# A change to a kernel

A Trainium2 kernel in raw Bass. Each change is traced through the code before it is run; then its result is given, and at the end why.

## The inputs

From the reference program:

~~~python
D_MODEL = 1024
BATCH = 1
SEQ = 256
DEPTH = 2
CTX_LEN = 256
GRID_W = 64
CONV_DIM = 512
CONV_K = 31
NA_HEADS = 8
HEAD_DIM = 64
NA_DIM = NA_HEADS * HEAD_DIM
NA_KH_MAX = 8
NA_KW = 16
ROPE_THETA = 10000.0
FFN_DIM = 2816
FFN_CONV_K = 3
N_BRANCH = 2
EPS = 1e-6
GLU_END = 2 * CONV_DIM
QKV_END = GLU_END + 3 * NA_DIM
IN_DIM = QKV_END + N_BRANCH * D_MODEL
N_MIXERS = 2
SB_HEADS = 16
SB_HEAD_DIM = D_MODEL // SB_HEADS
Q_BLOCK = 128
D_RNN = (D_MODEL * 5) // 4
LRU_BLOCKS = 10
LRU_BLOCK_W = D_RNN // LRU_BLOCKS
CONV_W = 4
LRU_C = 8.0
D_FF = ((8 * D_MODEL // 3 + 127) // 128) * 128
N_SUB = 3
MACARON_W = 0.5
N_SB_LAYERS = (DEPTH + 1) // 2
N_LRU_LAYERS = DEPTH // 2
_drawn_inputs = setup_inputs
def setup_inputs(seed=0):
    out = dict(first_inputs(seed))
    for name, value in second_inputs(seed + 1).items():
        if name != "x":
            out[name + "_2"] = value
    return out
def setup_inputs(seed=0):
    import zlib
    import numpy as np
    out = dict(_drawn_inputs(seed))
    spreads = {}
    factors = {'norm1_g': 8.0,
     'conv_dw_b': 6.096,
     'conv_ln_g': 8.0,
     'conv_ln_b': 8.0,
     'na_rpb': 8.0,
     'norm2_g': 5.443,
     'ffn_dw_b': 4.849,
     'lru_b_r_2': 7.524,
     'lru_b_i_2': 3.331,
     'final_norm_g_2': 2.803}
    for name, (base, spread) in spreads.items():
        noise = np.random.default_rng([zlib.crc32(name.encode()), seed]).standard_normal(out[name].shape)
        drawn = base * np.exp(spread * noise) if base else spread * noise
        out[name] = jnp.asarray(drawn.astype(out[name].dtype))
    for name, factor in factors.items():
        out[name] = (out[name] * factor).astype(out[name].dtype)
    return out
~~~

## The kernel

This version passes the check below. Parts that the changes do not touch are left out, as marked.

~~~python
from contextlib import ExitStack
from dataclasses import dataclass
import numpy as np
import concourse.bass as bass
from concourse import mybir
P = 128
D = 1024
T = 256
DC = D // P
GRID_W = 64
CONV_C, CONV_K = 4, 31
PAD = CONV_K // 2
UW = T + 2 * PAD + 2
HD = 64
NA_H, NA_C = 8, 4
SB_H = 16
FC = 22
FA = 12
RC = 10
LIN = (("x", 0), ("g", 0), ("x", 1), ("x", 2), ("x", 3), ("x", 4), ("g", 1), ("g", 2), ("g", 3), ("g", 4))
LIN_OPEN = {3: (0, 1), 4: (2,), 5: (3,), 6: (4,)}
LRU_PARTS = (range(0, 6), range(6, RC))
SLAB = 16 * P
CONV_PIECES = [0, 6, 10, 14] + [8, 8, 8, 6, 6, 6] + [2, 3, 3] * 2 + [3, 3, 3] * 4
CONV_AT = np.cumsum([0] + CONV_PIECES).tolist()
def conv_taps():
    taps, done, turn = [], [0] * CONV_C, list(range(CONV_C))
    for k, n in enumerate(CONV_PIECES):
        for _ in range(n):
            j = next(c for c in turn if c <= k and done[c] < CONV_K)
            turn.remove(j)
            turn.append(j)
            taps.append((done[j], j))
            done[j] += 1
    assert done == [CONV_K] * CONV_C
    return taps
CONV_TAPS = conv_taps()
LN_AT = 6
HALF = SLAB // 2
EPS = 1e-6
N_MOD_A, N_MOD_B = 6 * D // 256, 9 * D // 256
N_MOD = 2 * N_MOD_A + 2 * N_MOD_B
N_FIRST = 8
N_TWO = 16
FIRST = (0, 4, 1, 5, 2, 6, 3, 7)
N_PE = 22
N_BOTH = N_MOD_A + 8
SERIES = 10
WARM_MM = 14
Y_PARTS = (slice(0, 3), slice(3, 6), slice(6, DC))
TB = T + 2
SB_P = SB_H // 2
# ... lines 53 to 58 stand in the diff
ACT = mybir.ActivationFunctionType
RADD = bass.bass_isa.ReduceOp.add
AXX = mybir.AxisListType.X
NOTHING_LEFT = (N_FIRST,)
AHEAD = N_FIRST + (N_TWO - N_FIRST) // 2 - 1
def param_columns():
    at, n = {}, 0
    sizes = []
    for l in range(2):
        sizes += [(f"b_ada{l}", 48), (f"norm1{l}", 8), (f"norm2{l}", 8), (f"conv_w{l}", CONV_C * CONV_K),
                  (f"conv_b{l}", 4), (f"ln_g{l}", 4), (f"ln_b{l}", 4), (f"ffn_w{l}", 3 * 44), (f"ffn_b{l}", 44),
                  (f"mod_b{l}", 72), (f"norm_b{l}", 24)]
    sizes += [("final_a", 8), ("final_b", 8), ("lru_w", 40), ("lru_b", 10), ("lru_br", 10), ("lru_bi", 10),
              ("lru_lam", 10)]
    for name, k in sizes:
        at[name] = (n, k)
        n += k
    return at, n
PCOL, NPARAM = param_columns()
TCOL = {"ident": (0, 128), "ones": (128, 128), "ntri": (256, 128), "nones": (384, 128), "cos": (512, 256),
        "sin": (768, 256)}
NTAB = 1024
NMASK = 768
@dataclass
class Stage:
    kind: str
    src: tuple
    width: tuple
    bodies: int
    kc: int = 8
    arg: object = None
    mods: int = 0
    mods_from: int = 0
    mods_to: int = 0
    mods_last: int = 0
    turn_end: bool = False
    g0: int = 0
    l0: int = 0
    native: bool = False
    prev: object = None
    m0: int = 0
# ... lines 100 to 112 left out
def build(nc, a):
# ... lines 114 to 118 left out
    def norm(x, kind, l, v, need, dest="h", twice=False, fold=True):
        plan.append(("norm", dict(x=x, kind=kind, l=l, v=v, need=need, dest=dest, twice=twice, folds=fold, spread=False)))
    def attention(l, x):
        early = l == 0 and x == "ctx"
        mods = 2 * early
# ... lines 124 to 134 left out
        stage("out", a[f"w_out{l}"], SLAB, 2, mods=int(early), turn_end=early,
              arg=dict(x=x, kind="a", l=l, v=2, need=l * N_MOD_A + 12))
    def ffn_joint():
        part0 = None
        for part, (j0, n) in enumerate(((0, FA), (FA, FC - FA))):
            stage("upa", a["w_up0"], SLAB, n // 2, mods=1 + part, arg=dict(l=0), joint=True, j0=j0)
            stage("down", a[f"w_down0{part}"], n * P, 4, kc=n, mods=2, mods_last=3 if part else 4, joint=True, part0=part0,
                  arg=dict(x="ctx", kind="a", l=0, v=5, need=N_MOD_A, part=part))
            part0 = plan[-1][1]
    def ffn_a(l, x):
        norm(x, "a", l, 3, l * N_MOD_A + 20)
        stage("upa", a[f"w_up{l}"], SLAB, FC // 2, mods=1, mods_from=1, arg=dict(l=l))
        for part in range(2):
            stage("down", a[f"w_down{l}{part}"], (FA, FC - FA)[part] * P, 4, kc=(FA, FC - FA)[part], mods=int(part == 0),
                  arg=dict(x=x, kind="a", l=l, v=5, need=(l + 1) * N_MOD_A, part=part))
    def ffn_b(l, f, sub, mods=0, down=(0, 0), twice=False):
        base = 2 * N_MOD_A + l * N_MOD_B + 12 * sub
        norm("x", "b", l, 3 * sub, base + 8, twice=twice)
        stage("upb", a[f"w_gu{l}{f}"], SLAB, FC // 2, mods=1, mods_from=1, mods_to=mods)
        for part in range(2):
            stage("down", a[f"w_dn{l}{f}{part}"], (FA, FC - FA)[part] * P, 4, kc=(FA, FC - FA)[part],
                  mods=down[part], arg=dict(x="x", kind="b", l=l, v=3 * sub + 2, need=base + 12, part=part, half=True,
# ... lines 157 to 163 left out
    norm("ctx", "a", 1, 0, N_MOD_A + 8, dest="c")
    stage("q", a["w_k1"], SLAB, 1, arg=dict(dst="kc", rope=False, scale=1.0, conv=None))
    stage("v", a["w_v1"], SLAB, 1, arg=dict(dst="vc", conv=None, heads=NA_H))
    norm("x", "a", 1, 0, N_MOD_A + 8)
# ... lines 168 to 170 left out
    norm("x", "b", 0, 3, 2 * N_MOD_A + 20)
# ... lines 172 to 175 left out
    stage("out", a["w_sbo"], SLAB, 2, arg=dict(x="x", kind="b", l=0, v=5, need=2 * N_MOD_A + 24))
    ffn_b(0, 1, 2, 0, (1, 0))
    ffn_b(1, 0, 0, 0, (1, 0))
    norm("x", "b", 1, 3, 2 * N_MOD_A + N_MOD_B + 20)
    stage("lin", a["w_lin"], SLAB, RC // 2)
    plan.append(("lru", {}))
    stage("down", a["w_lout"], RC * P, 4, kc=RC,
          arg=dict(x="x", kind="b", l=1, v=5, need=2 * N_MOD_A + N_MOD_B + 24, part=2))
# ... lines 184 to 193 left out
    of_kind, seen, before, n_h, n_bias, had_x = {}, {}, None, 0, 0, False
    for what, s in plan:
        if what == "slabs":
            s.g0, s.l0, s.m0, s.e0, s.x0 = g, n_split, m, of_kind.get(s.kind, 0), xn
            n_split += 0 if s.native else 2 * s.bodies
            if s.mods == 1:
                s.mods_to = s.mods_to or s.bodies
                m += s.mods_to - s.mods_from
# ... lines 202 to 222 left out
        else:
# ... lines 224 to 227 left out
            if what == "norm":
# ... lines 229 to 237 left out
                s["row"] = 4 * (s["dest"] == "c")
# ... lines 239 to 243 left out
                elif s["spread"]:
                    waiting = s
                elif s["i"] and not s["fused"]:
# ... lines 247 to 267 left out
    assert m == N_MOD, m
    norms = [s for what, s in plan if what == "norm"]
    for what, s in plan:
        if what == "slabs" and s.norm_i is not None and norms[s.norm_i]["fold"]:
            assert norms[s.norm_i]["need"] <= s.m0, (s.kind, s.m0)
# ... lines 273 to 277 left out
    with ExitStack() as ctx:
        def sb(name, shape, dt=F32):
            return ctx.enter_context(nc.sbuf_tensor(name, shape, dt))
        def sem(name):
            return ctx.enter_context(nc.semaphore(name))
# ... lines 283 to 289 left out
        arena = sb("arena", [P, 11392])
# ... lines 291 to 295 left out
        modraw = sb("modraw", [P, 2, D])
        cact = sb("cact", [P, 2, D])
        ccol = sb("ccol", [P, DC, 32])
        modrow = sb("modrow", [P, 2, T])
        modcol = sb("modcol", [P, 2, 2 * N_MOD])
# ... lines 301 to 314 left out
        dst = {"q": view(0, NA_C, T), "k": view(1024, NA_C, T), "kc": view(3072, NA_C, T),
               "v": view(2048, 2, 512), "vc": view(4096, 2, 512),
               "sbq": view(0, DC, T), "sbk": view(2048, DC, T), "sbv": view(4096, 2, D)}
# ... lines 318 to 338 left out
        mod_spare = view(3072, 2, D)
# ... lines 340 to 349 left out
        mod_first = [e_plain[:, e, DC * k:DC * (k + 1), :].rearrange("p a b -> p (a b)")
                     .rearrange("p (c k) -> p c k", c=2) for e in range(2) for k in range(2)] \
            + [view(3072 + 2 * D * k, 2, D) for k in range(4)]
        mod_next = view(free0 + 2048, 2, D)
# ... lines 354 to 373 left out
            return std_c[:] if n["i"] == 2 else nrm[:, 3, :]
        def ups(s, j):
            return scr_joint if s.joint else scr
        def both(z):
            return z.rearrange("p (v t) -> p v t", v=2)
        def e_joint_part(e, c):
            return e_joint[:, e, c, :, :].rearrange("p v t -> p (v t)")
        def updated_at(s, k, v):
            if not s.joint:
                return s.x0 + k + 1
            if s.arg["part"] == 1 and isinstance(k, int) and k >= DC - 2:
                return s.x0 + 2 * (DC - 2) + 2 * (v == "x") + k - (DC - 2) + 1
            return s.x0 + 2 * k + 1 + (v == "x")
        def ctx_first(s, b):
            return s.joint and s.kind == "down" and s.arg["part"] == 1 and isinstance(b, int) and b == s.bodies - 1
        pb = [ctx.enter_context(nc.psum_tensor(f"bank_pair{k}", [P, 2, 512], F32)) for k in range(2)]
        ps_t = ctx.enter_context(nc.psum_tensor("ps_t", [P, 2, 512], F32))
        ps_o = ctx.enter_context(nc.psum_tensor("ps_o", [P, 2, 512], F32))
        ps_gate, ps_s = pb
        ps_row, ps_turn = [ps_o[:, k, 0:T] for k in range(2)], ps_t[:, 1, 0:T]
        def lane(m):
            return m % 2 if isinstance(m, int) and m < N_FIRST else 0
        def behind(m):
            return 1 if isinstance(m, int) and m < N_FIRST else 0
        def pcol(name, k=0, n=1):
            at = PCOL[name][0] + k
            return par[:, at:at + n]
        def pview(name, k):
            at, n = PCOL[name]
            return par[:, at:at + n].rearrange("p (c k) -> p c k", k=k)
        def table(name):
            at, n = TCOL[name]
            return tab[:, at:at + n]
        raw_in = [[sem(f"raw_in{p}{f}") for f in range(2)] for p in range(2)]
        hi_ready, lo_ready = sem("hi_ready"), sem("lo_ready")
        half_done = sem("half_done")
        ctx_done = sem("ctx_done")
        setup_in = [sem(f"setup_in{k}") for k in range(4)]
# ... lines 412 to 418 stand in the diff
        updated = sem("updated")
        sq_ready, sq_added, sum_ready, log_ready, std_ready = (
            sem(k) for k in ("sq_ready", "sq_added", "sum_ready", "log_ready", "std_ready"))
        norm_ready, hn_hi, hn_lo, hn_plain = sem("norm_ready"), sem("hn_hi"), sem("hn_lo"), sem("hn_plain")
        cols_ready, hp_hi, hp_lo, fix_mul, fix_add = (sem(k) for k in ("cols_ready", "hp_hi", "hp_lo", "fix_mul", "fix_add"))
        sq2_ready, sq2_added, sum2_ready, log2_ready, std2_ready = (
            sem(k) for k in ("sq2_ready", "sq2_added", "sum2_ready", "log2_ready", "std2_ready"))
        norm_out, x_gained = sem("norm_out"), sem("x_gained")
        glu_sig, glu_mul = sem("glu_sig"), sem("glu_mul")
        q_copied, r_copied, q_roped, v_copied = (sem(k) for k in ("q_copied", "r_copied", "q_roped", "v_copied"))
        conv_tap = sem("conv_tap")
        ln_sum, ln_centred, ln_sq, ln_var, ln_ms, ln_std = (sem(f"ln_{k}") for k in
                                                            ("sum", "centred", "sq", "var", "ms", "std"))
        ln_scaled, ln_hi, ln_lo = sem("ln_scaled"), sem("ln_hi"), sem("ln_lo")
        bias_in = [sem("bias_in0"), sem("bias_in1")]
        att_s, att_sum, att_cc, att_max, att_exp, att_inv, att_norm = (sem(f"att_{k}") for k in ("s", "sum", "cc", "max", "exp", "inv",
                                                                                           "norm"))
        att_t, att_tc, att_o, att_hi, att_lo = (sem(f"att_{k}") for k in ("t", "tc", "o", "hi", "lo"))
        gate_copied = sem("gate_copied")
        gm_sig, gm_mul, gm_sum, gm_hi, gm_lo = (sem(f"gm_{k}") for k in ("sig", "mul", "sum", "hi", "lo"))
        up_lin, up_tap, up_silu, up_mul, up_hi, up_lo = (sem(f"up_{k}") for k in
                                                         ("lin", "tap", "silu", "mul", "hi", "lo"))
        upb_side, upb_sum, upb_silu, upb_mul, upb_hi, upb_lo = (sem(f"upb_{k}") for k in
                                                                ("side", "sum", "silu", "mul", "hi", "lo"))
        st_z, st_zm, st_ln, st_sp, st_r, st_v, st_w, st_o, st_hi, st_lo = (
            sem(f"st_{k}") for k in ("z", "zm", "ln", "sp", "r", "v", "w", "o", "hi", "lo"))
        lin_lin, lin_tap, lin_gate = (sem(f"lin_{k}") for k in ("lin", "tap", "gate"))
        lg_in, lru_mm, lru_gates, lru_exp, lru_sq, lru_root, lru_gelu, lru_y, lru_hi, lru_lo = (
            sem(f"lru_{k}") for k in ("lg_in", "mm", "gates", "exp", "sq", "root", "gelu", "y", "hi", "lo"))
        stored, ccol_set, tab_in, warm_set = sem("stored"), sem("ccol_set"), sem("tab_in"), sem("warm_set")
        block = ctx.enter_context(nc.Block())
        def sweep(eng, s, body):
            n = s.bodies
            if s.fold is not None and n > 3 and s.kind != "lin":
                for b in range(2):
                    body(b, b == 0, False)
                with eng.Fori(2, n - 1) as b:
                    body(b, False, False)
                body(n - 1, False, True)
            elif n <= 3 or s.kind == "lin" or s.ahead is not None or s.kind == "down" and (
                    s.arg.get("scaled") or s.joint or s.m0 < 2 * N_MOD_A < s.m0 + s.mods * n):
                for b in range(n):
                    body(b, b == 0, b == n - 1)
            else:
                body(0, True, False)
                with eng.Fori(1, n - 1) as b:
# ... lines 465 to 489 left out
        def last_turn(s, b, p):
            q = s.prev
            if q is not None and q.turn_end and isinstance(b, int) and (b, p) == (0, 0):
                return q.m0 + q.mods * q.bodies - 1
# ... lines 494 to 523 left out
                load_first(k)
            load(first, 0, 1)
            sp.dma_start(tab[:, 2 * P:NTAB], a["tables"][:, 2 * P:NTAB]).then_inc(tab_in, 16)
            for what, s in plan:
                if what == "norm" and s["twice"]:
                    sp.wait_ge(att_max, NA_H * n_attn)
                    sp.dma_start(masks, a["masks"]).then_inc(masks_in, 16)
                if what != "slabs":
                    continue
                def body(b, is_first, last, s=s):
                    for p in range(2):
                        if not (s is first and is_first):
                            load(s, b, p)
                    if s.kind == "lin" and is_first:
                        sp.dma_start(w_lg, a["w_lg"].rearrange("p (k q m) -> p k q m", k=RC, q=2)).then_inc(lg_in, 16)
                sweep(sp, s, body)
            for f, ks in enumerate(Y_PARTS):
                sp.wait_ge(norm_out, f + 1)
                sp.dma_start(a["y"][:, ks, :], nsq[:, ks, :]).then_inc(stored, 16)
            sp.wait_ge(stored, 16 * len(Y_PARTS))
        @block.gpsimd
        def _(pool):
            def load_mod(m, c, freed, used):
                pool.wait_ge(freed, used)
                nc.gpsimd.dma_start(modraw[:, c, :], a["w_mod"][m, :, D * c:D * (c + 1)]).then_inc(mod_in[c], 16)
            nc.gpsimd.memset(ccol[:], 0.0).then_inc(ccol_set, 1)
            for c in range(2):
                load_mod(N_FIRST, c, first_in[N_FIRST - 1], 16)
            nc.gpsimd.dma_start(res["x"][:], a["x"]).then_inc(setup_in[3], 16)
            nc.gpsimd.dma_start(cact[:].rearrange("p v d -> p (v d)"), a["vectors"][:, 0:2 * D]).then_inc(vec_in[1], 16)
            for m in range(N_FIRST + 1, N_TWO, 2):
                for c in range(2):
                    pool.wait_ge(mod_mm, 2 * N_FIRST if m == N_FIRST + 1 else 2 * m - 3 + c)
                    nc.gpsimd.dma_start(mod_next[:, c, :], a["w_mod"][m, :, D * c:D * (c + 1)])\
                        .then_inc(mod_next_in[c], 16)
                for c in range(2):
                    load_mod(m + 1, c, mod_mm, 2 * m - 1 + c)
            with pool.Fori(N_TWO + 1, N_PE) as m:
                for c in range(2):
# ... lines 563 to 576 stand in the diff
            def link(ins):
                chain[0] += 1
                ins.then_inc(act_chain, 1)
                act.wait_ge(act_chain, chain[0])
            def split_hi(nx, f):
                if nx is None or nx[0].native:
                    return
                s, b, p = nx
                g, w = s.g0 + 2 * b + p, s.width[p] // 2
                act.wait_ge(raw_in[p][f], 16 * (s.g0 // 2) + 16 + 16 * b)
                wait_up(act, half_done, 2 * g - 3 + f)
                nc.scalar.activation(w_hi[:, p, HALF * f:HALF * f + w], raw[:, p, HALF * f:HALF * f + w], ACT.Copy)\
                    .then_inc(hi_ready, 1)
            act.wait_ge(vec_in[0], 16)
            nc.scalar.activation(ccol[:, :, 0:2], ccol[:, :, 0:2], ACT.Silu).then_inc(c_ready, 1)
            def lambda_exp():
                act.wait_ge(setup_in[0], 16)
                link(nc.scalar.activation(small[:, 4, :], pcol("lru_lam", 0, RC), ACT.Abs))
                nc.scalar.activation(small[:, 1, :], small[:, 4, :], ACT.Exp, scale=-1.0).then_inc(c_ready, 1)
            def mod_copy(m):
                act.wait_ge(mod_mm, 2 * m + 2)
                wait_up(act, mod_turn, m - behind(m))
                nc.scalar.activation(modrow[:, lane(m), :], ps_row[lane(m)], ACT.Copy).then_inc(mod_row, 1)
            def mods(s, b, p):
                if s.m0 < N_PE and s.mods == 2:
                    mod_copy(s.m0 + 2 * b + p)
                if s.m0 < N_PE and s.mods == 1 and p == 1:
                    mod_copy(s.m0 + b)
            def do_norm(n):
                i, x = n["i"], res[n["x"]]
                if i == 0:
                    act.wait_ge(eps_set, 1)
                    act.wait_ge(setup_in[2], 16)
                if not (i == 0 or n["fused"]):
                    return
                if i == 0:
                    for m in range(2):
                        mod_copy(m)
# ... lines 615 to 623 left out
                if n["twice"]:
                    nc.scalar.activation(sum2[:, 1, :], ps_t[:, 0, 0:T], ACT.Ln, bias=small[:, 0, 0:1], scale=1.0 / D)\
# ... lines 626 to 641 left out
                elif n["dest"] == "h" or n["i"] == 4:
# ... lines 643 to 647 left out
            def rough_std(n):
# ... lines 649 to 653 left out
                nc.scalar.activation(nrm[:, 2, :], total, ACT.Ln, bias=eps, scale=1.0 / D)\
# ... lines 655 to 657 left out
            def high_parts(n, ks):
                hi = h_pair(n)[0]
                for k in ks:
                    act.wait_ge(norm_ready, DC * n["ih"] + k + 1)
                    nc.scalar.activation(hi[:, k, :], scaled_of(n)[:, k, :], ACT.Identity,
                                         bias=cols[:, n["row"] + 1, k:k + 1]).then_inc(hn_hi, 1)
# ... lines 664 to 686 left out
            def prologue(s, b, p, last, folded):
                if s.joint and s.after is not None and isinstance(b, int) and (b, p) == (0, 0):
                    prepare(split_hi, s, b, p, last, True)
                elif not folded:
                    prepare(split_hi, s, b, p, last, ahead_by_one(s, b, p))
                elif p == 0:
# ... lines 693 to 781 left out
            def do_gate(s):
# ... lines 783 to 794 left out
                for h in range(NA_H + 2):
                    if h < NA_H:
# ... lines 797 to 810 left out
                        for t in range(2):
                            scores = ps_s[:, t, 0:keys] if is_ctx else att_p[:, h % 2, t, :]
                            ins = nc.scalar.activation(att_p[:, h % 2, t, 0:keys], scores, ACT.Exp,
                                                       bias=small[:, 4 + h % 2, t:t + 1],
                                                       accum_out=small[:, 6 + h % 2, t:t + 1])
# ... lines 816 to 854 left out
                if i == 0:
                    act.wait_ge(vec_in[1], 16)
                    nc.scalar.activation(cact[:], cact[:], ACT.Silu).then_inc(c_ready, 1)
# ... lines 858 to 932 left out
            def do_upa(s):
# ... lines 934 to 941 left out
                def step(b, p, last, has_tail, folded=False):
# ... lines 943 to 960 left out
                def body(b, is_first, last):
                    folded = is_first and s.fold is not None
                    step(b, 0, last, not is_first, folded)
                    step(b, 1, last, True, folded)
# ... lines 965 to 969 left out
                if s.j0:
                    act.wait_ge(vec_in[1], 32)
                    nc.scalar.activation(cact[:, 1, :], cact[:, 1, :], ACT.Silu).then_inc(c_ready, 1)
            def do_upb(s):
                def step(b, p, last, has_tail, folded=False):
# ... lines 975 to 991 left out
                def body(b, is_first, last):
                    step(b, 0, last, not is_first, is_first)
                    step(b, 1, last, True, is_first)
# ... lines 995 to 1008 left out
            def do_lin(s):
# ... lines 1010 to 1037 left out
                def body(b, is_first, last):
                    for p in range(2):
# ... lines 1040 to 1053 left out
                        elif j >= 8:
# ... lines 1055 to 1060 left out
                            decays(1)
                sweep(act, s, body)
            def do_lru(n):
                for k in range(RC):
                    act.wait_ge(lru_y, k + 1)
                    nc.scalar.activation(e_hi[:, k, :], l_gate[:, k, :], ACT.Copy).then_inc(lru_hi, 1)
            kinds = {"glu": do_glu, "q": do_q, "qr": do_q, "v": do_v, "gate": do_gate, "merge": do_merge, "out": do_residual,
                     "down": do_residual,
                     "upa": do_upa, "upb": do_upb, "lin": do_lin}
            others = {"norm": do_norm, "stick": do_stick, "lru": do_lru}
            for what, s in plan:
                kinds[s.kind](s) if what == "slabs" else others[what](s)
        @block.vector
        def _(dve):
            chain = [0]
            def link(ins):
                chain[0] += 1
                ins.then_inc(dve_chain, 1)
                dve.wait_ge(dve_chain, chain[0])
            def split_lo(nx, f):
                if nx is None or nx[0].native:
                    return
                s, b, p = nx
                w = s.width[p] // 2
                at = slice(HALF * f, HALF * f + w)
                dve.wait_ge(hi_ready, 2 * (s.l0 + 2 * b + p) + f + 1)
                nc.vector.tensor_tensor(w_lo[:, p, at], raw[:, p, HALF * f:HALF * f + w], w_hi[:, p, at].bitcast(F32),
                                        ALU.subtract).then_inc(lo_ready, 1)
            def mod_sums(m, nth=None):
                dve.wait_ge(mod_turn, (m if nth is None else nth) + 1)
                groups = ps_turn.rearrange("p (c g v) -> p v c g", c=2, g=4)[:, 0:2]
                nc.vector.tensor_reduce(modcol[:, :, bass.ds(2 * m, 2)], groups, AXX, ALU.add).then_inc(mod_done, 2)
            def mods(s, b, p, is_first=False, last=False):
                if last_turn(s, b, p) is not None:
                    mod_sums(last_turn(s, b, p))
                if s.m0 < N_PE:
                    if s.mods == 2:
                        mod_sums(s.m0 + 2 * b + p - 1)
# ... lines 1099 to 1121 stand in the diff
                link(nc.vector.memset(u_pad[:, :, 0:PAD], 0.0))
                link(nc.vector.memset(u_pad[:, :, PAD + T:UW], 0.0))
            nc.vector.memset(nsq[:, 0, :], 0.0).then_inc(warm_set, 1)
            link(nc.vector.memset(small[:, 0, :], EPS))
            nc.vector.memset(small[:, 0, 1:2], EPS * EPS).then_inc(eps_set, 1)
            def lambda_part(n):
                e_, u_, v_, p_ = small[:, 1, :], small[:, 2, :], small[:, 3, :], small[:, 4, :]
                if n == 0:
                    dve.wait_ge(c_ready, 2)
                    link(nc.vector.tensor_scalar(v_, e_, 2.0, None, ALU.add))
                    link(nc.vector.reciprocal(u_, v_))
                    link(nc.vector.tensor_tensor(u_, u_, e_, ALU.mult))
                    link(nc.vector.tensor_tensor(v_, u_, u_, ALU.mult))
                    link(nc.vector.tensor_scalar(p_, v_, 1.0 / (2 * SERIES + 1), None, ALU.mult))
                elif n <= SERIES // 2:
                    for k in (SERIES + 1 - 2 * n, SERIES - 2 * n):
                        times = v_ if k else u_
                        link(nc.vector.scalar_tensor_tensor(out=p_, in0=p_, scalar=1.0 / (2 * k + 1), in1=times,
                                                            op0=ALU.add, op1=ALU.mult))
                elif n == SERIES // 2 + 1:
                    link(nc.vector.tensor_scalar(u_, pcol("lru_lam", 0, RC), -1.0, 0.0, ALU.mult, ALU.max))
                    link(nc.vector.scalar_tensor_tensor(out=p_, in0=p_, scalar=2.0, in1=u_, op0=ALU.mult, op1=ALU.add))
                else:
                    for k, f in ((2, 8.0), (3, -8.0), (1, -16.0)):
                        link(nc.vector.tensor_scalar(small[:, k, :], p_, f, None, ALU.mult))
            def mod_vector(r, v, out, plus, ks=range(DC), need=None):
                if r["kind"] == "a":
                    base, bcol, w = 48 * r["l"], f"b_ada{r['l']}", 1 if r["x"] == "ctx" else 0
# ... lines 1150 to 1156 stand in the diff
            def first_columns(n, q):
                ks = range(2 * q, 2 * q + 2)
                mod_vector(n, 0, 1, 0.0, ks, 2 * q + 2)
                mod_vector(n, 1, 0, 1.0, ks, 2 * q + 2)
                link(nc.vector.tensor_tensor(cols[:, 0, 2 * q:2 * q + 2], cols[:, 0, 2 * q:2 * q + 2],
                                             pcol("norm10", 2 * q, 2), ALU.mult))
            def newton_rsqrt(ms, rough, t, r):
                link(nc.vector.tensor_tensor(t, ms, rough, ALU.mult))
                link(nc.vector.scalar_tensor_tensor(out=t, in0=t, scalar=-0.5, in1=rough, op0=ALU.mult, op1=ALU.mult))
                link(nc.vector.scalar_tensor_tensor(out=r, in0=t, scalar=1.5, in1=rough, op0=ALU.add, op1=ALU.mult))
            def norm_columns(n):
                kind, l, v = n["kind"], n["l"], n["v"]
                wait_up(dve, hn_hi, DC * n["ih"])
                scale = cols[:, n["row"], :]
                mod_vector(n, v, n["row"] + 1, 0.0)
                mod_vector(n, v + 1, n["row"], 1.0)
                gain = {("a", 0): pcol(f"norm1{l}", 0, 8), ("a", 3): pcol(f"norm2{l}", 0, 8)}[(kind, v)] \
                    if kind == "a" else pcol(f"norm_b{l}", 8 * (v // 3), 8)
                if n["twice"]:
                    link(nc.vector.tensor_tensor(scale, scale, pcol("final_a", 0, 8), ALU.mult))
                ins = nc.vector.tensor_tensor(scale, scale, gain, ALU.mult)
                if n["fold"]:
                    ins.then_inc(cols_ready, 1)
                    dve.wait_ge(cols_ready, n["fo"] + 1)
                else:
                    link(ins)
            def shift_lo(n):
                dve.wait_ge(hp_hi, (DC + 1) * n["fo"] + 1)
                for (ks, hi), (_, lo) in zip(hp_parts(n, 0), hp_parts(n, 1)):
                    ins = nc.vector.tensor_tensor(lo[:, :, T:TB], shift_columns(ks), hi[:, :, T:TB].bitcast(F32),
                                                  ALU.subtract)
                ins.then_inc(hp_lo, 1)
            def scaled_lo(n, k):
                dve.wait_ge(hp_hi, (DC + 1) * n["fo"] + k + 2)
                nc.vector.scalar_tensor_tensor(out=hp(n, 1, k)[:, 0:T], in0=res[n["x"]][:, k, :],
                                               scalar=cols[:, 0, :].unsqueeze(2)[:, k, :],
                                               in1=hp(n, 0, k)[:, 0:T].bitcast(F32), op0=ALU.mult, op1=ALU.subtract)\
                    .then_inc(hp_lo, 1)
# ... lines 1195 to 1199 left out
            def prologue(s, b, p, last, folded):
                if s.joint and s.after is not None and isinstance(b, int) and (b, p) == (0, 0):
                    prepare(split_lo, s, b, p, last, True)
                elif not folded:
                    prepare(split_lo, s, b, p, last, ahead_by_one(s, b, p))
                elif p == 0:
# ... lines 1206 to 1214 left out
            def root(total, out, rough=nrm[:, 1, :], t=nrm[:, 2, :], eps=EPS):
                link(nc.vector.scalar_tensor_tensor(out=t, in0=total, scalar=D * eps, in1=rough, op0=ALU.add,
                                                    op1=ALU.mult))
                link(nc.vector.scalar_tensor_tensor(out=t, in0=t, scalar=-0.5 / D, in1=rough, op0=ALU.mult,
                                                    op1=ALU.mult))
                link(nc.vector.scalar_tensor_tensor(out=out, in0=t, scalar=1.5, in1=rough, op0=ALU.add, op1=ALU.mult))
            def scaled(n, ks):
                x = res[n["x"]]
                for k in ks:
                    nc.vector.scalar_tensor_tensor(out=scaled_of(n)[:, k, :], in0=x[:, k, :],
                                                   scalar=cols[:, n["row"], k:k + 1], in1=std_of(n), op0=ALU.mult,
                                                   op1=ALU.mult).then_inc(norm_ready, 1)
            def low_parts(n, ks):
                hi, lo = h_pair(n)
                for k in ks:
                    dve.wait_ge(hn_hi, DC * n["ih"] + k + 1)
                    nc.vector.scalar_tensor_tensor(out=lo[:, k, :], in0=scaled_of(n)[:, k, :],
                                                   scalar=cols[:, n["row"] + 1, k:k + 1],
                                                   in1=hi[:, k, :].bitcast(F32), op0=ALU.add,
                                                   op1=ALU.subtract).then_inc(hn_lo, 1)
            def add_squares(n, k):
# ... lines 1236 to 1238 left out
                nc.vector.tensor_tensor(sq[:, 0, :], sq[:, 0, :], sq[:, k, :], ALU.add).then_inc(sq_added, 1)
                if n["twice"]:
                    dve.wait_ge(sq2_ready, k + 1)
                    wait_up(dve, sq2_added, k - 1)
                    nc.vector.tensor_tensor(nsq2[:, 0, :], nsq2[:, 0, :], nsq2[:, k, :], ALU.add).then_inc(sq2_added, 1)
# ... lines 1244 to 1261 left out
            def do_norm(n):
# ... lines 1263 to 1274 left out
                elif n["fused"]:
# ... lines 1276 to 1285 left out
                if n["twice"]:
                    dve.wait_ge(sum_ready, i + 1)
                    link(nc.vector.tensor_scalar(sum2[:, 2, :], ps_t[:, 0, 0:T], EPS, None, ALU.mult))
                    nc.vector.tensor_tensor(sum2[:, 0, :], sum2[:, 2, :], ps_t[:, 1, 0:T], ALU.add).then_inc(sum2_ready, 1)
# ... lines 1290 to 1340 left out
            def conv_piece(l, k0, i):
# ... lines 1342 to 1344 left out
                for n in range(n0, n1):
                    t, j = CONV_TAPS[n]
                    o, u = cy[:, j, :], u_pad[:, j, t:t + T]
                    if t == 0:
                        dve.wait_ge(glu_mul, 4 * i + j + 1)
                        ins = nc.vector.tensor_scalar(o, u, w[:, j, 0:1], pcol(f"conv_b{l}", j), ALU.mult, ALU.add)
                    else:
                        dve.wait_ge(conv_tap, base + CONV_TAPS.index((t - 1, j)) + 1)
                        ins = nc.vector.scalar_tensor_tensor(out=o, in0=u, scalar=w[:, j, t:t + 1], in1=o,
                                                             op0=ALU.mult, op1=ALU.add)
                    ins.then_inc(conv_tap, 1)
            def do_q(s):
                r = s.arg
                def body(b, is_first, last):
                    for p in range(2):
# ... lines 1360 to 1366 left out
                        if r["rope"]:
# ... lines 1368 to 1374 left out
                            nc.vector.tensor_tensor(o, o, q_sw, ALU.add).then_inc(q_roped, 1)
# ... lines 1376 to 1381 left out
            def st_softplus(k):
                w, zm = sb_z[:, k % 3, 0], sb_z[:, k % 3, 1]
                dve.wait_ge(st_ln, k + 1)
                nc.vector.scalar_tensor_tensor(out=w, in0=zm, scalar=0.0, in1=w, op0=ALU.max, op1=ALU.add)\
                    .then_inc(st_sp, 1)
            def st_mask(k):
# ... lines 1388 to 1392 left out
                nc.vector.tensor_tensor(sb_z[:, k % 3, 1], ps_t[:, :, 0:384], far, ALU.add).then_inc(st_zm, 1)
            def st_add(k):
                dve.wait_ge(st_r, k + 1)
                nc.vector.tensor_tensor(sb_z[:, k % 3, 1], ps_o[:, :, 0:384], sb_z[:, k % 3, 1], ALU.add)\
# ... lines 1397 to 1421 left out
            def do_gate(s):
# ... lines 1423 to 1431 left out
                for h in range(NA_H + 1):
                    if h < NA_H:
# ... lines 1434 to 1436 left out
                        else:
                            wait_up(dve, att_t, a0 + h - 1)
                            dve.wait_ge(bias_in[h % 2], 16 * (NA_H // 2 * n_["n_bias"] + h // 2 + 1))
                            nc.vector.tensor_tensor(att_p[:, h % 2, :, 0:256], ps_s[:, :, 0:256], bias[:, h % 2, :, :],
                                                    ALU.add).then_inc(att_sum, 1)
# ... lines 1442 to 1467 left out
                    if h == LN_AT + 1:
                        dve.wait_ge(ln_var, i + 1)
                        nc.vector.tensor_scalar(ln_r[:, 0, :], ps_o[:, 1, T:2 * T], 1.0 / width, EPS, ALU.mult, ALU.add)\
# ... lines 1471 to 1493 left out
            def do_merge(s):
                def body(b, is_first, last):
                    for p in range(2):
# ... lines 1497 to 1501 left out
                        for f in range(2):
# ... lines 1503 to 1509 left out
                            nc.vector.tensor_tensor(scr2[:, 0, f, :], scr[:, f, 0, :], scr[:, f, 1, :], ALU.add)\
# ... lines 1511 to 1530 left out
            def gate_columns(r, x0, row=2):
                half = r.get("half")
                wait_up(dve, updated, x0)
                mod_vector(r, r["v"], row, 0.0 if r["kind"] == "a" else 1.0)
# ... lines 1535 to 1540 left out
            def add_product(s, k, j, p, q):
# ... lines 1542 to 1545 left out
                nc.vector.scalar_tensor_tensor(out=x[:, k, :], in0=pb[p][:, q, 0:T],
                                               scalar=cols[:, 2, :].unsqueeze(2)[:, k, :], in1=x[:, k, :],
                                               op0=ALU.mult, op1=ALU.add).then_inc(updated, 1)
            def joint_product(s, k, p, v):
# ... lines 1550 to 1559 left out
                nc.vector.scalar_tensor_tensor(out=x[:, k, :], in0=pb[p][:, q, at:at + T],
                                               scalar=cols[:, 2 if v == "x" else 6, :].unsqueeze(2)[:, k, :],
                                               in1=x[:, k, :], op0=ALU.mult, op1=ALU.add).then_inc(updated, 1)
            def do_down_joint(s):
# ... lines 1564 to 1568 left out
                def body(b, is_first, last):
                    for p in range(2):
# ... lines 1571 to 1589 left out
                        if n is not None:
                            if is_first and p == 1:
                                norm_columns(n)
                            elif not is_first:
# ... lines 1594 to 1659 left out
            def do_upa(s):
# ... lines 1661 to 1673 left out
                def step(b, p, last, has_tail, folded=False):
# ... lines 1675 to 1681 left out
                    for n, (q, left) in enumerate(((0, 1), (1, 1), (0, 0), (1, 0))):
# ... lines 1683 to 1687 left out
                        nc.vector.scalar_tensor_tensor(out=o, in0=i_, scalar=taps[:, c, 0:1] if left else
                                                       taps[:, c, 2:3], in1=o, op0=ALU.mult, op1=ALU.add)\
# ... lines 1690 to 1692 left out
                def body(b, is_first, last):
                    folded = is_first and s.fold is not None
                    step(b, 0, last, not is_first, folded)
                    if not folded:
                        mods(s, b, 0, is_first, last)
                    step(b, 1, last, True, folded)
# ... lines 1699 to 1703 left out
            def do_upb(s):
# ... lines 1705 to 1708 left out
                def step(b, p, last, has_tail, folded=False, with_mods=True):
# ... lines 1710 to 1715 left out
                    if not folded:
                        w = e - 2 * (s.e0 // FC + 1)
                        dve.wait_ge(upb_side, w + 1)
                        nc.vector.tensor_tensor(z, pb[p][:, :, 0:T], z, ALU.add).then_inc(upb_sum, 1)
# ... lines 1720 to 1722 left out
                    if folded:
                        ins = nc.vector.scalar_tensor_tensor(out=scr[:, p, 1, :], in0=z[:, 1, :],
                                                             scalar=cols[:, 3, 2 * p + 1:2 * p + 2],
                                                             in1=scr[:, p, 0, :], op0=ALU.add, op1=ALU.mult)
# ... lines 1727 to 1729 left out
                def body(b, is_first, last, with_mods=True):
                    step(b, 0, last, not is_first, is_first, with_mods)
                    step(b, 1, last, True, is_first, with_mods)
                if s.mods_to == s.bodies:
                    sweep(dve, s, body)
                else:
                    body(0, True, False)
                    body(1, False, False)
                    with dve.Fori(2, s.mods_to) as b:
                        body(b, False, False)
                    with dve.Fori(s.mods_to, s.bodies - 1) as b:
# ... lines 1741 to 1755 left out
            def lru_square(f):
# ... lines 1757 to 1760 left out
                nc.vector.scalar_tensor_tensor(out=l_t[:, at, :], in0=l_a2[:, at, :], scalar=1.0, in1=l_t[:, at, :],
                                               op0=ALU.add, op1=ALU.mult).then_inc(lru_sq, 1)
# ... lines 1763 to 1766 left out
            def lru_scan(f):
                for j in LRU_PARTS[f]:
                    ins = nc.vector.tensor_tensor_scan(l_x[:, j, :], l_r[:, j, :], l_i[:, j, :], 0.0,
                                                       ALU.mult, ALU.add)
# ... lines 1771 to 1784 left out
            def do_lin(s):
                w = pview("lru_w", 4)
                def taps(i, z):
                    for n in range(6):
# ... lines 1789 to 1794 left out
                        nc.vector.scalar_tensor_tensor(out=l_x[:, c, k:T], in0=z[:, f, 0:T - k],
                                                       scalar=w[:, c, 3 - k:4 - k], in1=l_x[:, c, k:T],
                                                       op0=ALU.mult, op1=ALU.add).then_inc(lin_tap, 1)
# ... lines 1798 to 1831 left out
        def _(pe):
# ... lines 1833 to 1838 left out
            def mod_rows(m, tile, halves=(0, 1), arrived=None, came=mod_in):
                for c in halves:
                    if arrived is not None:
                        pe.wait_ge(came[c], arrived)
                    if c == 0:
                        wait_up(pe, mod_row, m - behind(m))
# ... lines 1845 to 1847 left out
                    ins.then_inc(mod_mm, 1)
            def mod_turns(m):
                pe.wait_ge(mod_row, m + 1)
                wait_up(pe, mod_done, 2 * m)
# ... lines 1852 to 1854 left out
                ins.then_inc(mod_turn, 1)
            def mods(s, b, p):
                if last_turn(s, b, p) is not None:
                    mod_turns(last_turn(s, b, p))
                if s.m0 >= N_PE or not s.mods or whole(s) and p == 0:
                    return
                m = s.m0 + (2 * b + p if s.mods == 2 else b)
# ... lines 1862 to 1864 left out
                if s.m0 >= N_TWO:
                    mod_rows(m, modraw, halves, 16 * (m - AHEAD))
                elif (m - N_FIRST) % 2 == 0:
                    mod_rows(m, modraw, halves, 16 * ((m - N_FIRST) // 2 + 1))
# ... lines 1869 to 1909 left out
            for what, s in plan:
# ... lines 1911 to 1918 left out
                elif what == "norm" and s["plain"] is not None:
# ... lines 1920 to 1923 left out
            def free_banks(s, b, p, is_first):
                if s.fold is not None and b_is_one(b):
                    pe.wait_ge(fix_mul, 2 * s.fold["fo"] + p + 1)
                elif not is_first:
                    pe.wait_ge(*freed(s, b - 1, p))
                elif prior[id(s)] is not None:
                    q = prior[id(s)]
                    pe.wait_ge(*freed(q, q.bodies - 1, 1 if q.kind == "gate" else p))
            def half(s, b, p, f, is_first):
# ... lines 1933 to 1962 left out
                else:
                    xs = chunks(s, b, p, f)
                    n, one = len(xs), s.kind == "down"
                    for k, x in enumerate(xs):
# ... lines 1967 to 1969 left out
                        elif s.kind == "gate":
# ... lines 1971 to 2041 left out
            def joint_body(s, b, p, is_first):
# ... lines 2043 to 2056 left out
                elif ctx_first(s, b):
# ... lines 2058 to 2065 left out
                elif s.kind == "down" and is_first:
# ... lines 2067 to 2242 left out
            def do_slabs(s):
                def body(b, is_first, last):
                    for p in range(2):
# ... lines 2246 to 2250 left out
                        elif s.fold is not None and is_first:
# ... lines 2252 to 2254 left out
                        elif s.fold is not None and b_is_one(b) and p == 0:
                            mods(s, b, p)
                            slab_two(s)
                        elif s is first and is_first and p == 0:
                            mods(s, b, p)
                        elif s.after is not None and is_first and p == 0:
                            mods(s, b, p)
                            slab_after_norm(s)
                        elif s.kind == "merge" and is_first and p == 0:
                            merge_first(s)
                        elif s is after_lru and is_first:
                            lout_first(s, p)
                        elif s.kind == "out" and is_first and p == 0:
# ... lines 2268 to 2303 left out
            def do_norm(n):
                if n["i"] == 0:
# ... lines 2306 to 2308 left out
                    pe.wait_ge(c_ready, 1)
# ... lines 2310 to 2405 left out
            for what, s in plan:
                if what == "slabs":
                    (do_gate if s.kind == "gate" else do_slabs)(s)
                elif what != "lru":
# ... lines 2410 to 2452 left out
def _relative_bias(rpb):
    t = np.arange(T)
    row, col = t // GRID_W, t % GRID_W
    start = np.clip(col - 8, 0, GRID_W - 16)
    inside = (col[None, :] >= start[:, None]) & (col[None, :] < start[:, None] + 16)
    dr = row[None, :] - row[:, None] + 7
# ... lines 2459 to 2461 left out
def arrays_of(i):
# ... lines 2463 to 2500 left out
    for m in range(N_PE):
        w = i["w_ada"][m // N_MOD_A][:, 256 * (m % N_MOD_A):256 * (m % N_MOD_A + 1)]
        a["w_mod"][m] = w.reshape(DC, P, 256).transpose(1, 0, 2).reshape(P, 2 * D)
    a["vectors"] = np.ascontiguousarray(np.broadcast_to(np.concatenate([i["c"][0], i["c_ctx"], i["c_2"][0]]), (P, 3 * D)))
# ... lines 2505 to 2524 left out
def kernel(**inputs):
# ... lines 2526 to 2534 left out
    return np.ascontiguousarray(y.transpose(1, 0, 2).reshape(D, T).T).reshape(1, T, D)
~~~

## The check

Each version is built for the chip and then run in the instruction-level simulator with its race detector on. The run must end, and the outputs must be finite and agree with the reference within bounds. A version can fail by a data race, a semaphore race, a deadlock, NaN or inf, wrong values, a read of memory that it has not written, or a refusal by the build. The simulator fills memory that was never written with NaN and refuses most reads of bytes that still belong to an earlier tile.

## Change 1, to the kernel above

~~~diff
--- before.py
+++ after.py
@@ -53,6 +53,7 @@
 LRU_WARM = (8, 3)
 SBO_EARLY = 2
 ST_AHEAD = 3
+FOLDS = 10
 F32 = mybir.dt.float32
 F32R = mybir.dt.float32r
 ALU = mybir.AluOpType
@@ -412,7 +413,7 @@
         first_in = [sem(f"first_in{k}") for k in range(N_FIRST)]
         mod_in = [sem("mod_in0"), sem("mod_in1")]
         mod_next_in = [sem("mod_next_in0"), sem("mod_next_in1")]
-        mod_mm, mod_row, mod_turn, mod_done = (sem(f"mod_{k}") for k in ("mm", "row", "turn", "done"))
+        mod_mm, mod_row, mod_turn, mod_done, mod_pool, mod_step = (sem(f"mod_{k}") for k in ("mm", "row", "turn", "done", "pool", "step"))
         vec_in = [sem(f"vec_in{k}") for k in range(2)]
         c_ready, masks_in, eps_set = sem("c_ready"), sem("masks_in"), sem("eps_set")
         dve_chain, act_chain = sem("dve_chain"), sem("act_chain")
@@ -563,14 +564,41 @@
                     load_mod(m, c, mod_mm, 2 * m - 1 + c)
             for c in range(2):
                 load_mod(N_PE, c, mod_mm, 2 * N_PE - 1 + c)
-            with pool.Fori(N_PE + 1, N_BOTH + 4) as m:
-                for c in range(2):
-                    load_mod(m, c, mod_done, 2 * m - 1 + c)
-            pool.wait_ge(mod_done, 2 * N_BOTH)
+            def product_sum(tile, v, out, done):
+                nc.gpsimd.tensor_tensor(tile, modraw[:, 1, :], cact[:, v, :], ALU.mult).then_inc(mod_step, 1)
+                for k in range(1, FOLDS):
+                    w = D >> k
+                    pool.wait_ge(mod_step, done + k)
+                    nc.gpsimd.tensor_tensor(tile[:, 0:w], tile[:, 0:w], tile[:, w:2 * w], ALU.add).then_inc(mod_step, 1)
+                pool.wait_ge(mod_step, done + FOLDS)
+                return nc.gpsimd.tensor_tensor(out, tile[:, 0:1], tile[:, 1:2], ALU.add)
+            def both_vectors(m):
+                pool.wait_ge(mod_in[1], 16 * (m - AHEAD))
+                product_sum(mod_spare[:, 1, :], 1, modcol[:, 1, bass.ds(2 * m + 1, 1)], 2 * FOLDS * (m - N_PE))
+                product_sum(modraw[:, 1, :], 0, modcol[:, 0, bass.ds(2 * m + 1, 1)], 2 * FOLDS * (m - N_PE) + FOLDS)                    .then_inc(mod_pool, 1)
+            def first_vector(m, v):
+                pool.wait_ge(mod_in[1], 16 * (m - AHEAD))
+                product_sum(modraw[:, 1, :], v, modcol[:, 0, bass.ds(2 * m + 1, 1)], FOLDS * (m + N_BOTH - 2 * N_PE))                    .then_inc(mod_pool, 1)
+            def next_block(m):
+                load_mod(m, 1, mod_pool, m - N_PE)
+                load_mod(m, 0, mod_done, 2 * m)
+            pool.wait_ge(c_ready, 3)
+            both_vectors(N_PE)
+            with pool.Fori(N_PE + 1, N_BOTH) as m:
+                next_block(m)
+                both_vectors(m)
+            next_block(N_BOTH)
             nc.gpsimd.dma_start(cact[:, 1, :], a["vectors"][:, 2 * D:3 * D]).then_inc(vec_in[1], 16)
-            with pool.Fori(N_BOTH + 4, N_MOD) as m:
-                for c in range(2):
-                    load_mod(m, c, mod_done, 2 * m - 1 + c)
+            first_vector(N_BOTH, 0)
+            with pool.Fori(N_BOTH + 1, 2 * N_MOD_A) as m:
+                next_block(m)
+                first_vector(m, 0)
+            next_block(2 * N_MOD_A)
+            pool.wait_ge(c_ready, 4)
+            first_vector(2 * N_MOD_A, 1)
+            with pool.Fori(2 * N_MOD_A + 1, N_MOD) as m:
+                next_block(m)
+                first_vector(m, 1)
         @block.scalar
         def _(act):
             chain = [0]
@@ -1099,23 +1127,22 @@
                     if s.mods == 1 and p == whole(s) and not (is_first and s.m0 in NOTHING_LEFT):
                         mod_sums(s.m0 + b - 1)
                 elif s.mods == 2:
-                    for c in range(2):
-                        mod_product(s, s.m0 + 2 * b + p, c)
-                elif s.mods == 1 and not (is_first and s.mods_from):
-                    mod_product(s, s.m0 + b - s.mods_from, p)
-            def mod_product(s, m, p):
+                    mod_product(s, s.m0 + 2 * b + p)
+                elif s.mods == 1 and p == 0 and not (is_first and s.mods_from):
+                    mod_product(s, s.m0 + b - s.mods_from)
+            def mod_product(s, m):
                 at = m if isinstance(m, int) else s.m0
                 second_block = at >= 2 * N_MOD_A
                 dve.wait_ge(c_ready, 4 if second_block else 3)
-                dve.wait_ge(mod_in[p], 16 * (m - AHEAD))
+                dve.wait_ge(mod_in[0], 16 * (m - AHEAD))
                 if at < N_BOTH:
-                    dve.wait_ge(mod_done, 2 * m - 1 + p)
-                    nc.vector.scalar_tensor_tensor(out=mod_spare[:, p, :], in0=modraw[:, p, :], scalar=1.0, in1=cact[:, 1, :],
+                    dve.wait_ge(mod_done, 2 * m)
+                    nc.vector.scalar_tensor_tensor(out=mod_spare[:, 0, :], in0=modraw[:, 0, :], scalar=1.0, in1=cact[:, 1, :],
                                                    op0=ALU.mult, op1=ALU.mult,
-                                                   accum_out=modcol[:, 1, bass.ds(2 * m + p, 1)])
-                nc.vector.scalar_tensor_tensor(out=modraw[:, p, :], in0=modraw[:, p, :], scalar=1.0,
+                                                   accum_out=modcol[:, 1, bass.ds(2 * m, 1)])
+                nc.vector.scalar_tensor_tensor(out=modraw[:, 0, :], in0=modraw[:, 0, :], scalar=1.0,
                                                in1=cact[:, int(second_block), :], op0=ALU.mult, op1=ALU.mult,
-                                               accum_out=modcol[:, 0, bass.ds(2 * m + p, 1)]).then_inc(mod_done, 1)
+                                               accum_out=modcol[:, 0, bass.ds(2 * m, 1)]).then_inc(mod_done, 2)
             def pad_edges(s):
                 if s.prev is not None and s.prev.kind == "v":
                     dve.wait_ge(half_done, 2 * s.g0)
@@ -1150,7 +1177,10 @@
                 else:
                     base, bcol, w = 96 + 72 * r["l"], f"mod_b{r['l']}", 0
                 k, n = ks.start, len(ks)
-                dve.wait_ge(mod_done, 2 * (r["need"] if need is None else need))
+                blocks = r["need"] if need is None else need
+                dve.wait_ge(mod_done, 2 * blocks)
+                if blocks > N_PE:
+                    dve.wait_ge(mod_pool, blocks - N_PE)
                 src = modcol[:, w, base + 8 * v + k:base + 8 * v + k + n]
                 link(nc.vector.scalar_tensor_tensor(out=cols[:, out, k:k + n], in0=src, scalar=plus,
                                                     in1=pcol(bcol, 8 * v + k, n), op0=ALU.add, op1=ALU.add))
~~~

### Trace

1. The hunks, in order.
- `FOLDS = 10` is new.
- Semaphores `mod_pool` and `mod_step` are new.
- The Pool stream now computes half 1 of blocks 22 to 119. It uses `modraw[:, 1]`, `mod_spare[:, 1]`, `cact` and the odd columns of `modcol`. Loads are regated on `mod_pool` and `mod_done`, and the `cact[:, 1]` reload moves.
- The DVE's `mods` and `mod_product` handle half 0 only, and `mod_done` rises by 2 at once.
- `mod_vector` also waits on `mod_pool`.

2. Constants: N_MOD_A = 24, N_MOD_B = 36, N_MOD = 120, N_PE = 22, N_BOTH = 24 + 8 = 32, AHEAD = 8 + 4 - 1 = 11.

3. Does the fold arithmetic close? The product takes `mod_step` to done+1. k = 1..9 gives w = 512, 256, ..., 2. Each add waits done+k and raises the count to done+k+1. At k = 9, columns 0:2 take 0:2 + 2:4, and the count is done+10. The last add waits done + `FOLDS`, then sums columns 0 and 1. All 1024 terms are included once. Only free-dimension offsets move, so each Q7 core stays on its own partitions. All operands are in SBUF, so no PSUM rule applies to this engine.

4. Do the `mod_step` bases agree between blocks? Block 22 uses 0 and 10, block 23 uses 20 and 30, and block 31 uses 180 and 190, ending at 200. `first_vector(32)` uses 10 * (32 + 32 - 44) = 200. Block 47 uses 350, block 48 uses 360, and block 119 uses 1070, ending at 1080. The final adds do not touch `mod_step`. Only Pool increments it and each wait follows a single chain, so this closes.

5. Is the unsignalled final add for vector 1 covered? It writes `modcol[:, 1, 2m+1]`. The later vector 0 final add increments `mod_pool`. By the Trainium skill's GPSIMD page, an instruction's completion needs all eight cores, and each core takes instructions in order. When `mod_pool` fires, every core has finished the earlier add. The next write of `mod_spare[:, 1]` comes after `load_mod(m, 1, mod_pool, m - N_PE)`, so it is ordered too.

6. Are the loads right? The `mod_in` counts: block 8 is the first, blocks 10, 12, 14, 16 bring 5, blocks 17 to 21 bring 10, and block 22 brings 11. `16 * (m - AHEAD)` at m = 22 is 176 = 16 * 11. Block 23 half 1 waits `mod_pool` >= 1, given by `both_vectors(22)`. Half 0 waits `mod_done` >= 46, given by the DVE after its last read and in-place write of block 22. Block 119 waits `mod_pool` 97 and `mod_done` 238. Blocks 22 to 118 have provided both.

7. Is `cact[:, 1]` reloaded too early? `next_block(32)` waits `mod_pool` 10 and `mod_done` 64. Pool and DVE have both finished block 31, the last to use the ctx vector. The ACT waits `vec_in[1]` 32 and raises `c_ready`. Pool waits `c_ready` 4 before block 48, while blocks 32 to 47 use `cact[:, 0]`. No cycle appears: the reload needs only earlier blocks.

8. Does the DVE count hold? `mod_product` runs once per block when `mods == 1` and `p == 0`, and once per (b, p) when `mods == 2`. Its final instruction adds 2. The accumulators write even columns only and Pool writes odd ones. `mod_vector` for need 24 waits `mod_done` 48 and `mod_pool` 2. For need 32 it waits 64 and 10. For need <= 22 all columns come from `mod_sums`. Some call sites in folded bodies are left out and are not judged.

9. Who else owns `mod_spare[:, 1, :]`, and when may Pool first write it? `mod_spare = view(3072, 2, D)`, so half 1 is arena words 4096 to 5119. `dst["vc"]` is `view(4096, 2, 512)`, the same words exactly. `"kc"` is 3072 to 4095, the DVE's half 0. `mod_first` covered these words too, for blocks below 8. Their PE reads precede `mod_mm` 44, which gates the load of block 22, so that overlap closes.

10. The waits before the first Pool write are `pool.wait_ge(c_ready, 3)` and `pool.wait_ge(mod_in[1], 176)`. The latter follows the load gated by `load_mod(N_PE, c, mod_mm, 2 * N_PE - 1 + c)`. Both mark early points:
- `c_ready` 3 comes from the ACT's Silu of `cact` under `if i == 0`, in the first attention's gate code.
- `mod_mm` 44 is the PE finishing block 21. Blocks below N_PE go through the PE, and in layer 0 attention carries blocks only when `early = l == 0 and x == "ctx"`. The ctx "out" stage has `mods=int(early), turn_end=early`, and `last_turn` closes its last block in the next stage. This matches the PE blocks ending there.

`both_vectors(N_PE)` has no `mod_done` wait and no wait on any attention semaphore.

11. Where did the old writes stand? Only `mod_product` wrote `mod_spare`, in DVE program order inside a stage with mods. Attention on "x" has `mods = 2 * early` = 0. Block 22 is therefore first due in `ffn_joint`, whose first stage has `mods=1 + part`. DVE program order put the write after the layer 0 "x" attention. Pool now leaves that order and can write right after the ctx "out" stage's last modulation product.

12. Is `vc` live then? For "x", `att_p[:, h % 2, :, 0:256]` is `ps_s[:, :, 0:256]` plus bias, while the ctx case takes scores directly from `ps_s`. A separate `att_cc` semaphore exists for further scores. Layer 1 fills `kc` and `vc` from ctx before the "x" norm, through `w_k1` and `w_v1`. The "x" attention thus takes context keys and values from these buffers. In layer 0 they come from the ctx attention and must survive the "x" stages, which fill `k` and `v` at 1024 and 2048. The exact layer 0 stage lines are left out. The only context slots in `dst` are `kc` and `vc`, so the reading is strong though not printed.

13. Trace of block 22. ctx "out" runs and the PE raises `mod_mm` to 44. Pool's DMA fills `modraw[:, 1]` and `mod_in[1]` reaches 176. Pool writes `modraw[:, 1] * cact[:, 1]` over words 4096 to 5119, then folds there. Meanwhile the "x" attention of layer 0 still has glu, q, k, v and gate ahead. The PE's attention-times-V matmuls read `vc` in that gate. Nothing orders the Pool write against those reads or makes it wait for them. The finite overwrite would also spoil the attention values, but the unordered access is met first.

14. Is the other end of the overlap safe? Layer 1's `vc` write follows the ctx norm with need 32, where `mod_vector` waits `mod_pool` 10. Pool's last scratch use is block 31. That end closes; the start does not.

15. Weighing: the fold, counts, load gates and vector reload hold. The fault is the lost program order of the `mod_spare[:, 1]` writer against readers of the aliased `vc` in layer 0's "x" attention. A data race is expected, with wrong values behind it. The remaining doubt is the omitted layer 0 stage list.

Verdict before the run: it fails with a data race (chance of passing: 17 in 100).

### Result

The version failed with a data race.

~~~text
RaceCondition: Single-core race (core 0)
READ(arena) without proper synchronization with prior op WRITE(arena) which is Pool instruction #41, but this READ is only synchronized with Pool instructions through #5.
Prior Instruction I-1963 :  PL TensorTensor wait:S[mod_step]>=2 out=[dt.float32@arena_set+4096:[[11392, 128], [1, 256]]] in=[dt.float32@arena_set+4096:[[11392, 128], [1, 256]], dt.float32@arena_set+4352:[[11392, 128], [1, 256]]] op=AluOpType.add  update:S[mod_step]++1
Current Instruction I-15893 :  PE Matmult out=[dt.float32@ps_o_set:[[1024, 64], [1, 128]]] in=[dt.float32@arena_set+9856:[[11392, 128], [1, 128]], dt.float32@arena_set+4096:[[11392, 128], [1, 64]]] start_tensor_calc=False stop_tensor_calc=False tile_size=(128, 64) tile_position=(0, 0) 
~~~

## Trying a fix

Step 13 found this. I-1963 is a fold add of `both_vectors(N_PE)`, at arena word 4096; I-15893 is the PE matmul reading `vc` there. Pool needs the DVE's place in program order: `mod_done` 46, raised by block 22's product after the layer 0 "x" attention, supplies it.

~~~diff
--- before.py
+++ after.py
@@ -584,4 +584,5 @@
                 load_mod(m, 0, mod_done, 2 * m)
             pool.wait_ge(c_ready, 3)
+            pool.wait_ge(mod_done, 2 * N_PE + 2)
             both_vectors(N_PE)
             with pool.Fori(N_PE + 1, N_BOTH) as m:
~~~

The PE's `vc` reads precede the out product that the DVE awaits before block 22, so `mod_done` 46 orders them before Pool's scratch write. That DVE product needs only the `mod_in[0]` load already issued and `c_ready` 3, so no cycle forms. Block 23's increment needs a load issued after the new wait. Later blocks already wait for `mod_done`. The remaining risk is a second fault in the left-out folded bodies or joint stages. Chance of passing: 80 in 100.

The patched version passed the check.

The pass confirms that the added wait orders Pool's first scratch write in the simulator; it was not run on a chip. It cures the fault and gives up the overlap of Pool's block 22 arithmetic with the DVE's work up to and including its own product of block 22. That this product stands after the layer 0 "x" attention, and that the DVE awaits an out product before it, rests on left-out lines. "needs only" is too narrow: `dve.wait_ge(mod_done, 2 * m)` also asks for 44, which does not depend on Pool's arithmetic.

## Why change 1 failed

Separate engines are ordered through semaphores alone, as the code shows and the Trainium skill's architecture page states. Before the change, `mod_product` was the writer of both halves of `mod_spare`, and the DVE's program order, with its waits on the PE along the way, kept those writes behind the readers of `vc`: the kernel before the change passed the race detector, and so did the patch that ties Pool to the DVE's block 22. The waits on the PE that cover the last of those reads stand in left-out lines. On a chip nothing would keep the early write from overwriting live values.

The trace in hindsight. Steps 9 to 13 decided it, and they hold: the alias with `vc`, the two early waits, the lost DVE order. Steps 11 to 13 leaned on the unprinted layer 0 stage list, and step 10 placed the Silu behind `c_ready` 3 in the gate code although the lines just before it are left out; the first message settles that the PE reads those words unordered with Pool's write. The pass of the patched version supports steps 3 to 8 and 14 in the simulator. The spoiled values that step 13 foresees were not observed in a run of their own.

To carry over. When work moves from one engine's stream to another, list each scratch buffer it writes, find every view aliasing those bytes, and check that semaphores, directly or through a chain, order the new stream after the earlier reads and writes that the old engine's program order had covered, and order later conflicting accesses after the new stream.
